# A change to a kernel

A Trainium2 kernel in raw Bass. Each change is traced through the code before it is run; then its result is given, and at the end why.

## The inputs

From the reference program:

~~~python
D_MODEL = 1024
BATCH = 1
SEQ = 1024
DEPTH = 1
PLE_DIM = 256
EXPAND = 2
D_MIX = EXPAND * D_MODEL
D_HGRN = D_MIX // 2
D_FOX = D_MIX - D_HGRN
HGRN_HEAD_DIM = 128
HGRN_HEADS = D_HGRN // HGRN_HEAD_DIM
FOX_HEAD_DIM = 64
FOX_HEADS = D_FOX // FOX_HEAD_DIM
HGRN_CHUNK = 32
FOX_BLOCK = 128
NORM_EPS = 1e-6
D_IN = 4 * D_HGRN + 4 * D_FOX + FOX_HEADS
SPLIT_POINTS = tuple(D_HGRN * j for j in range(1, 5)) + tuple(4 * D_HGRN + D_FOX * j for j in range(1, 5))
DEPTH_2 = 2
GRID_W = 64
CTX_LEN = 256
N_MIXERS = 2
HEAD_DIM = 64
N_HEADS = D_MODEL // HEAD_DIM
A_KV_HEADS = 4
A_GROUPS = N_HEADS // A_KV_HEADS
A_WINDOW = 128
A_BLOCK = 128
A_INNER = N_HEADS * HEAD_DIM
A_KV_DIM = A_KV_HEADS * HEAD_DIM
A_IN_DIM = 2 * A_INNER + 2 * A_KV_DIM
B_KH_MAX = 8
B_KW = 16
B_QW = 16
B_REG_W = 2 * B_KW
B_INNER = N_HEADS * HEAD_DIM
B_IN_DIM = 4 * B_INNER
ROPE_BASE = 10000.0
LN_EPS = 1e-5
NEG_INF = -1e30
DEEPNORM_ALPHA = (2.0 * DEPTH_2) ** 0.25
N_LAYERS_B = DEPTH_2 // 2
def setup_inputs(seed=0):
    out = dict(first_inputs(seed))
    for name, value in second_inputs(seed + 1).items():
        if name != "x":
            out[name + "_2"] = value
    return out
def setup_inputs(seed=0):
    import zlib
    import numpy as np
    out = dict(_drawn_inputs(seed))
    spreads = {}
    factors = {'b_ada_2': 8.0, 'a_sink_2': 45.56, 'b_rel_bias_2': 4.457, 'ctx_2': 2.828}
    for name, (base, spread) in spreads.items():
        noise = np.random.default_rng([zlib.crc32(name.encode()), seed]).standard_normal(out[name].shape)
        drawn = base * np.exp(spread * noise) if base else spread * noise
        out[name] = __import__('jax').numpy.asarray(drawn.astype(out[name].dtype))
    for name, factor in factors.items():
        out[name] = (out[name] * factor).astype(out[name].dtype)
    return out
~~~

## The kernel

This version passes the check below. Parts that the changes do not touch are left out, as marked.

~~~python
from contextlib import ExitStack
import numpy as np
import concourse.bass as bass
from concourse import mybir
F32 = mybir.dt.float32
F32R = mybir.dt.float32r
ALU = mybir.AluOpType
ACT = mybir.ActivationFunctionType
AX = mybir.AxisListType.X
ds = bass.ds
P = 128
T = 1024
D = 1024
C = 256
TC = T + C
KT = D // P
CH = 512
PLE = 256
HG = 8
PAIRS = 8
HD = 64
HGRN_CHUNK = 32
LEVELS = 7
GRID_W = 64
# ... lines 25 to 30 left out
K_ID, K_TRI, K_WIN, K_COL, K_ROW, K_END = 0, 128, 256, 256 + 640, 256 + 640 + 64, 256 + 640 + 64 + 9
# ... lines 32 to 38 left out
U_A_OUT = U_A + 20
# ... lines 40 to 43 left out
def build_program(nc, a, stop=99):
    ctx = ExitStack()
    def sb(name, shape, dt=F32, at=None):
        return (at or ctx).enter_context(nc.sbuf_tensor(name, shape, dt))
    def sem(name):
        return ctx.enter_context(nc.semaphore(name))
    with ctx:
        ps = ctx.enter_context(nc.psum_tensor("ps", [P, 8 * CH], F32))
        def bank(b, n=1):
            return ps[:, b * CH:(b + n) * CH]
# ... lines 54 to 57 left out
        ident = consts[:, K_ID:K_ID + P]
# ... lines 59 to 73 left out
        w_used = sem("w_used")
# ... lines 75 to 79 left out
        def project(pe, n, slot, hi, lo, chunks, done, tiles=range(KT), first=0, start=True, stop=True, last=True):
            pe.wait_ge(w_ready, n + 1)
            for c, (cols, out, waits) in enumerate(chunks):
                for s, v in waits:
                    pe.wait_ge(s, v)
                for i, k in enumerate(tiles):
                    for p, (w, u) in enumerate(((whi, hi), (whi, lo), (wlo, hi))):
                        mm = pe.matmul(out, w(slot, k), u[:, first + i, cols],
                                       start=start and i == 0 and p == 0,
                                       stop=stop and i == len(tiles) - 1 and p == 2)
                mm.then_inc(w_used if last and c == len(chunks) - 1 else done, 1)
# ... lines 91 to 222 left out
                def unit(j, b, waits):
                    project(pe, n + j, j % 2, u_hi, u_lo,
                            [(slice(c * CH, c * CH + CH), bank(b + c), waits if c == 0 else []) for c in range(2)],
                            h_chunk)
# ... lines 227 to 327 left out
        def hgrn_dve(dve):
# ... lines 329 to 340 left out
            with dve.Fori(0, HG) as h:
# ... lines 342 to 417 left out
                dve.tensor_tensor(o_n[:].rearrange("p (j t) -> p j t", t=P),
                                  bank(4, 2).rearrange("p (j t) -> p j t", t=P),
                                  rs8[:].unsqueeze(2).broadcast_to([P, 8, P]), ALU.mult).then_inc(h_on, 1)
                dve.wait_ge(h_y, h + 1)
                dve.scalar_tensor_tensor(o_n[:], bank(6, 2), head_vec[:, 0:1], silu_h[:],
                                         ALU.mult, ALU.mult).then_inc(h_yt, 1)
# ... lines 424 to 445 stand in the diff
                self.y_lo = sb(f"{name}_y_lo", [P, q_cols], F32R, area)
                self.scored = sem(f"{name}_scored")
# ... lines 448 to 491 stand in the diff
                            o = ps[:, (u % 2) * 2 * CH + pc:(u % 2) * 2 * CH + pc + n]
                            pe.matmul(o, q, k2a[u % 2][:, kc:kc + n], start=True, stop=False)
                            mm = pe.matmul(o, q, k2b[u % 2][:, kc:kc + n], start=False, stop=True)
# ... lines 495 to 598 stand in the diff
                for part, src in ((0, self.y_hi), (1, self.y_lo)):
                    act.dma_start(y_dram[part, ds(y_index, 1), :, 0:cols].rearrange("a p t -> (a p) t"),
                                  src[:].bitcast(F32)).then_inc(self.spilled, 16)
# ... lines 602 to 604 left out
                                  ALU.subtract).then_inc(self.lo_done, 1)
# ... lines 606 to 618 stand in the diff
        fb = sb("fb", [16, 1], at=ph3)
        nf_b = sb("nf_b", [P, 2, T], at=ph3)
# ... lines 621 to 632 left out
        f_lo = sem("f_lo")
        f_v = sem("f_v")
        f_g = sem("f_g")
        f_vt = sem("f_vt")
        f_vc = sem("f_vc")
# ... lines 638 to 648 left out
        def fz_act_part(act):
# ... lines 650 to 662 left out
            nc.scalar.activation(nf[r], nf[r], ACT.Ln, bias=1.0).then_inc(fz_act, 1)
            nc.scalar.activation(cond[:].rearrange("p a b -> p (a b)"), cond[:].rearrange("p a b -> p (a b)"),
                                 ACT.Silu).then_inc(cond_set, 1)
            act.wait_ge(fz_done, 1)
            act.dma_start(nf_dram, nf[r]).then_inc(nf_stored, 16)
# ... lines 668 to 675 stand in the diff
            r = slice(0, 16)
# ... lines 677 to 680 left out
        def fox_pe(pe):
            with pe.Fori(0, PAIRS) as it:
                n = it * 4 + U_FOX
                def unit(j, b, waits):
                    project(pe, n + j, j % 2, u_hi, u_lo,
                            [(slice(c * CH, c * CH + CH), bank(b + c), waits if c == 0 else []) for c in range(2)],
# ... lines 687 to 703 stand in the diff
                act.wait_ge(fox.shifted, it * fox.NA)
# ... lines 705 to 721 left out
                for hd in range(2):
                    for half in range(2):
                        ins = nc.scalar.copy(fx_k2a[hd][rows_of(half), :], bank(2, 2)[rows_of(hd)])
                ins.then_inc(f_hi, 1)
                load_ada(1)
                act.wait_ge(fox.chunk, it * 4 + 3)
                act.wait_ge(w_used, it * 4 + (U_FOX + 3))
# ... lines 729 to 739 stand in the diff
            dve.wait_ge(cond_set, 1)
            with dve.Fori(0, PAIRS) as it:
                dve.wait_ge(fox.turned, it * fox.NG)
# ... lines 743 to 809 left out
        def two_chunks(b, waits):
            return [(slice(c * CH, c * CH + CH), bank(b + c), waits if c == 0 else []) for c in range(2)]
        def out1_pe(pe):
            pe.wait_ge(y4_loaded, 16 * 32)
            with pe.Fori(0, KT // 2) as i:
                for m in range(2):
                    n = i * 4 + (U_OUT + 2 * m)
                    free = [(o_added, i * 2 + (m - 1))] if m else [(o_added, i * 2)]
                    project(pe, n, 0, y_hi, y_lo, two_chunks(2 * m, free), o_chunk, stop=False)
# ... lines 819 to 825 stand in the diff
            with act.Fori(0, KT // 2) as i:
# ... lines 827 to 932 left out
        class Layer:
# ... lines 934 to 975 left out
            def span(self, b, waits=()):
                return [(slice(t, t + n), ps[:, b * CH + t:b * CH + t + n], waits if t == 0 else [])
                        for t, n in self.chunks]
            def flat(self, b):
                return ps[:, b * CH:b * CH + self.cols]
            def pe(self, pe, mixer):
                pe.wait_ge(self.y_loaded, 16 * 2 * (self.base + KT))
                n = len(self.chunks)
                with pe.Fori(0, KT // 2) as i:
                    for m in range(2):
                        project(pe, i * 2 + (self.n_out + m), m, self.yh, self.yl,
                                self.span(3 * m, [(self.gated, i * 2 + (self.base + max(m - 1, 0)))]), self.chunk)
                for k in range(KT):
                    if k == 0:
                        pe.wait_ge(self.added, self.base + KT)
                    for t, w in self.chunks:
                        mm = pe.matmul(ps[:, t:t + w], ones_mean[:], self.h[:, k, t:t + w],
                                       start=k == 0, stop=k == KT - 1)
                mm.then_inc(self.mean_sum, 1)
                for k in range(KT):
                    pe.wait_ge(self.sq_set, self.base + k + 1)
                    for t, w in self.chunks:
                        mm = pe.matmul(ps[:, 3 * CH + t:3 * CH + t + w], ones_mean[:], self.sq[:, k % 2, t:t + w],
                                       start=k == 0, stop=k == KT - 1)
# ... lines 1000 to 1006 stand in the diff
                                      ).then_inc(self.y_loaded, 16)
# ... lines 1008 to 1055 left out
            def __init__(self, l, name, h_of, first=None):
                self.l, self.h_of = l, h_of
                self.area = ctx.enter_context(ExitStack())
                self.hi = sb(f"{name}_u_hi", [P, KT, TC], F32R, self.area)
                self.lo = sb(f"{name}_u_lo", [P, KT, TC], F32R, self.area)
                self.base = l * KT
                if first is None:
                    self.made = sem("u_made")
                    self.hi_set = sem("u_hi_set")
                    self.lo_set = sem("u_lo_set")
                else:
                    self.made, self.hi_set, self.lo_set = first.made, first.hi_set, first.lo_set
# ... lines 1068 to 1090 left out
        def window_block(b):
            if b >= 8:
                lo, hi = 0, 0
# ... lines 1094 to 1111 stand in the diff
        ph6.close()
        wa_shuf = wa.l[:].rearrange("p s w -> p (s w)")[:, 0:T]
# ... lines 1114 to 1118 left out
        a_lo = sem("a_lo")
        a_vt = sem("a_vt")
        a_vc = sem("a_vc")
        a_g = sem("a_g")
        def wa_pe(pe):
            pe.wait_ge(mod_a.lo_set, KT)
            with pe.Fori(0, 2) as j:
                def unit(i, b, waits):
# ... lines 1127 to 1133 stand in the diff
                mm.then_inc(a_vt, 1)
# ... lines 1135 to 1145 stand in the diff
            act.dma_start(rope[:], a["rope"]).then_inc(a_loaded, 16)
            act.dma_start(nsink[:], a["a_sink"].broadcast_to([P, 16])).then_inc(a_loaded, 16)
            with act.Fori(0, 2) as j:
                def copied(i, b, scale=1.0):
                    act.wait_ge(wa.chunk, j * 20 + 2 * (i + 1))
# ... lines 1151 to 1155 left out
                for kk in range(2):
                    for half in range(2):
                        ins = nc.scalar.copy(wa_k2a[kk][rows_of(half), :], wa.y[rows_of(kk), :])
                ins.then_inc(a_hi, 1)
                act.wait_ge(a_lo, j * 5 + 1)
# ... lines 1161 to 1170 stand in the diff
                    act.wait_ge(a_turned, j * 5 + (g + 2))
                    for hd in range(2):
                        ins = nc.scalar.copy(wa.q2[hd][rows_of(hd), :], wa.y[rows_of(hd), :])
                    ins.then_inc(a_hi, 1)
                    act.wait_ge(wa.chunk, j * 20 + 2 * (4 + 2 * g))
                    act.wait_ge(w_used, j * 10 + (U_A + 4 + 2 * g))
                    nc.scalar.activation(wa.silu[:], layer_a.flat(3), ACT.Silu).then_inc(a_g, 1)
                    wa.act(act, it)
                    wa.finish_act(act, it, it, TC)
# ... lines 1180 to 1191 stand in the diff
                def rotate(i, n, it):
                    dve.drain()
                    dve.wait_ge(wa.turned, it * wa.NG)
# ... lines 1195 to 1210 left out
                for g in range(4):
# ... lines 1212 to 1214 left out
                    for hd in range(2):
                        r = rows_of(hd)
                        ins = dve.tensor_tensor(wa.q2[hd][rows_of(1 - hd), :], wa.y[r, :],
                                                wa.q2[hd][r, :].bitcast(F32), ALU.subtract)
                    ins.then_inc(a_lo, 1)
                    dve.drain()
# ... lines 1221 to 1227 stand in the diff
                        return [(0, n + C, win[:, 3 * P - n:])]
                    wa.dve(dve, it, lambda u, nm: dve.tensor_copy(nm, head_sink[:, u % 2:u % 2 + 1]), masks)
                    wa.finish_dve(dve, it)
        mod_a.area.close()
        layer_a = Layer(0, "la", U_A_OUT, TC)
        mod_b = Modulated(1, "nb", lambda k, i: layer_a.h[:, k, T:TC] if i else layer_a.h[:, k, 0:T], mod_a)
# ... lines 1234 to 1236 left out
        def near_block(b):
            rs = min(max(2 * b - 4, 0), 8)
# ... lines 1239 to 1259 stand in the diff
        b_vt = sem("b_vt")
        b_vc = sem("b_vc")
        b_g = sem("b_g")
        layer_b = Layer(1, "lb", U_B_OUT, T, layer_a)
        def nb_pe(pe):
# ... lines 1265 to 1283 stand in the diff
            with act.Fori(0, PAIRS) as it:
                act.wait_ge(nb.shifted, it * nb.NA)
                for hd in range(2):
                    act.dma_start(nb_bias[:, hd, :], a["rel_bias"][ds(it * 2 + hd, 1)].rearrange("a p n -> (a p) n")
                                  ).then_inc(b_loaded, 16)
# ... lines 1289 to 1295 stand in the diff
                for hd in range(2):
                    for half in range(2):
                        ins = nc.scalar.copy(nb_k2a[hd][rows_of(half), :], layer_a.flat(3)[rows_of(hd)])
                ins.then_inc(b_hi, 1)
                act.wait_ge(nb.chunk, it * 6 + 5)
                act.wait_ge(w_used, it * 4 + (U_B + 3))
# ... lines 1302 to 1321 stand in the diff
                    rows = nb_bias[:, hd, :].rearrange("p (r c) -> p r c", c=GRID_W)
                    dve.tensor_tensor(rows, rows, consts[:, K_COL:K_COL + GRID_W].unsqueeze(1)
                                      .broadcast_to([P, 14, GRID_W]), ALU.add)
                dve.drain()
                for hd in range(2):
                    rows = nb_bias[:, hd, :].rearrange("p (r c) -> p r c", c=GRID_W)[:, 2:11, :]
                    dve.tensor_tensor(nb_mid[:, hd, C:].rearrange("p (r c) -> p r c", c=GRID_W), rows,
# ... lines 1329 to 1335 stand in the diff
                for hd in range(2):
                    for half in range(2):
                        ins = dve.tensor_tensor(nb_k2b[hd][rows_of(half), :], layer_a.flat(3)[rows_of(hd)],
                                                nb_k2a[hd][0:HD, :].bitcast(F32), ALU.subtract)
                ins.then_inc(b_lo, 1)
# ... lines 1341 to 1361 left out
        block = ctx.enter_context(nc.Block())
# ... lines 1363 to 1425 left out
def _unit(w, c0, width=P):
    cols = w[:, c0:c0 + width]
    if cols.shape[1] < width:
        cols = np.concatenate([cols, np.zeros((w.shape[0], width - cols.shape[1]), w.dtype)], 1)
# ... lines 1430 to 1434 left out
    wa, wao, wb, wbo = a_w_in_2[0], a_w_out_2[0], b_w_in_2[0], b_w_out_2[0]
# ... lines 1436 to 1472 left out
    first = np.clip(qc - 8, 0, GRID_W - 16)
# ... lines 1474 to 1518 left out
~~~

## The check

Each version is built for the chip and then run in the instruction-level simulator with its race detector on. The run must end, and the outputs must be finite and agree with the reference within bounds. A version can fail by a data race, a semaphore race, a deadlock, NaN or inf, wrong values, a read of memory that it has not written, or a refusal by the build. The simulator fills memory that was never written with NaN and refuses most reads of bytes that still belong to an earlier tile.

## Change 1, to the kernel above

~~~diff
--- before.py
+++ after.py
@@ -424,22 +424,16 @@
                 dve.wait_ge(h_hi, h + 1)
                 dve.tensor_tensor(yh_lo[:], o_n[:], yh_hi[:].bitcast(F32), ALU.subtract).then_inc(h_lo, 1)
         class Attention:
-            def __init__(self, name, blocks, halves, width, keys, q_cols, v_blocks, area):
+            def __init__(self, name, blocks, halves, width, keys, q_cols, area, ahead=2):
                 self.blocks, self.halves, self.name = blocks, halves, name
-                self.NA = 2 * len(blocks)
-                self.groups = []
-                for u in range(self.NA):
-                    n = len(blocks[u // 2]["chunks"])
-                    self.groups += [(u, c, min(c + 4, n)) for c in range(0, n, 4)]
-                self.NG = len(self.groups)
-                assert self.NG % 2 == 0
-                self.NH = len(halves)
+                self.NB, self.NA, self.NH = len(blocks), 2 * len(blocks), len(halves)
                 self.q2 = [sb(f"{name}_q2_{i}", [P, q_cols], F32R, area) for i in range(2)]
-                self.l = sb(f"{name}_l", [P, 2, width], at=area)
-                self.pt = sb(f"{name}_pt", [P, 2, CH], at=area)
+                self.l = sb(f"{name}_l", [P, 3, width], at=area)
+                self.pt = sb(f"{name}_pt", [P, 3, CH], at=area)
                 self.nm = sb(f"{name}_nm", [P, self.NA, 2], at=area)
-                self.o_s = sb(f"{name}_o", [P, CH], at=area)
-                self.r_s = sb(f"{name}_r", [P, CH], at=area)
+                self.rs = sb(f"{name}_rs", [P, self.NA], at=area)
+                self.ri = sb(f"{name}_ri", [P, self.NA], at=area)
+                self.o_tok = sb(f"{name}_o_tok", [P, self.NB, P], at=area)
                 self.silu = sb(f"{name}_silu", [P, q_cols], at=area)
                 self.y = sb(f"{name}_y", [P, q_cols], at=area)
                 self.y_hi = sb(f"{name}_y_hi", [P, q_cols], F32R, area)
@@ -448,44 +442,75 @@
                 self.shifted = sem(f"{name}_shifted")
                 self.exped = sem(f"{name}_exped")
                 self.turned = sem(f"{name}_turned")
-                self.out_of = [sem(f"{name}_copied_act"), sem(f"{name}_copied_dve")]
+                self.copied = {"act": sem(f"{name}_copied_act"), "dve": sem(f"{name}_copied_dve")}
                 self.valued = sem(f"{name}_valued")
                 self.left = sem(f"{name}_left")
-                self.gated = sem(f"{name}_gated")
                 self.hi_done = sem(f"{name}_hi_done")
                 self.lo_done = sem(f"{name}_lo_done")
                 self.spilled = sem(f"{name}_spilled")
                 self.chunk = sem(f"{name}_chunk")
-                self.steps = self.sequence()
-            def sequence(self):
-                steps, last = [("S", 0)], None
-                def value(g):
-                    steps.append(("V", g))
-                    u = self.groups[g][0]
-                    if g == self.NG - 1 or self.groups[g + 1][0] != u:
+                self.plan(ahead)
+            def plan(self, ahead):
+                self.groups, self.copier, self.place, self.v_place = [], [], [], []
+                self.steps = [("S", u) for u in range(min(ahead, self.NA))]
+                load, waiting, late = {"act": 0, "dve": 0}, [], []
+                def add(group, eng, cost):
+                    load[eng] += cost
+                    self.place.append(self.copier.count(eng))
+                    self.v_place.append(sum(g[0] == "P" for g in self.groups))
+                    self.groups.append(group)
+                    self.copier.append(eng)
+                    self.steps.append(("T", len(self.groups) - 1))
+                def value():
+                    g = waiting.pop(0)
+                    self.steps.append(("V", g))
+                    _, u, _, c1 = self.groups[g]
+                    if u % 2 and c1 == len(self.blocks[u // 2]["chunks"]):
+                        self.steps.append(("O", u // 2))
                         for hf, bs in enumerate(self.halves):
                             if u // 2 == bs[-1]:
-                                steps.append(("O", hf, u % 2))
-                                if u % 2:
-                                    steps.append(("F", hf))
-                for g, (u, c0, _) in enumerate(self.groups):
-                    if c0 == 0 and u + 1 < self.NA:
-                        steps.append(("S", u + 1))
-                    steps.append(("T", g))
-                    if last is not None:
-                        value(last)
-                    last = g
-                value(last)
-                return steps
-            def half_of(self, block):
-                return next(i for i, bs in enumerate(self.halves) if block in bs)
-            def pe(self, pe, it, k2a, k2b, v, before_scores, before_turn, before_value):
+                                late.append(hf)
+                for u in range(self.NA):
+                    if u + ahead < self.NA:
+                        self.steps.append(("S", u + ahead))
+                    blk = self.blocks[u // 2]
+                    n, w = len(blk["chunks"]), blk["width"]
+                    load["act"] += 200 + 0.83 * w
+                    load["dve"] += 250 + 1.04 * w + (100 if u % 2 else 0)
+                    for hf in [late.pop(0)] if late else []:
+                        add(("Y", hf), "dve", 60 + 1.04 * P * len(self.halves[hf]))
+                    parts = (n + 3) // 4
+                    if n > 2:
+                        parts = max(parts, 2)
+                    for i in range(parts):
+                        c0, c1 = n * i // parts, n * (i + 1) // parts
+                        cost = {"act": 190 + 0.83 * P * (c1 - c0), "dve": 70 + 1.04 * P * (c1 - c0)}
+                        eng = min(cost, key=lambda e: load[e] + cost[e])
+                        add(("P", u, c0, c1), eng, cost[eng])
+                        waiting.append(len(self.groups) - 1)
+                        if len(waiting) > 2:
+                            value()
+                while waiting:
+                    value()
+                for hf in late:
+                    add(("Y", hf), "dve", 0)
+                self.NG = len(self.groups)
+                self.NV = sum(g[0] == "P" for g in self.groups)
+                self.copies = {e: self.copier.count(e) for e in load}
+            def last_group(self, u):
+                return max(g for g, x in enumerate(self.groups) if x[0] == "P" and x[1] == u)
+            def all_copied(self, it):
+                return [(self.copied[e], it * self.copies[e]) for e in ("act", "dve")]
+            def group_copied(self, it, g):
+                e = self.copier[g]
+                return self.copied[e], it * self.copies[e] + (self.place[g] + 1)
+            def pe(self, pe, it, k2a, k2b, v, before):
                 for step in self.steps:
                     if step[0] == "S":
                         u = step[1]
                         blk = self.blocks[u // 2]
                         pe.wait_ge(self.shifted, it * self.NA + max(u - 1, 0))
-                        for s, w in before_scores(u):
+                        for s, w in before.get(step, []):
                             pe.wait_ge(s, w)
                         q = self.q2[u % 2][:, blk["b"] * P:(blk["b"] + 1) * P]
                         for pc, kc, n in blk["runs"]:
@@ -495,104 +520,107 @@
                         mm.then_inc(self.scored, 1)
                     elif step[0] == "T":
                         g = step[1]
-                        u, c0, c1 = self.groups[g]
-                        pe.wait_ge(self.exped, it * self.NA + (u + 1))
-                        pe.wait_ge(self.out_of[g % 2], it * (self.NG // 2) + g // 2)
-                        for s, w in before_turn(g):
+                        for s, w in [self.group_copied(it, g - 2)] if g >= 2 else self.all_copied(it):
                             pe.wait_ge(s, w)
-                        for c in range(c0, c1):
-                            pc, n, _ = self.blocks[u // 2]["chunks"][c]
-                            mm = pe.transpose(ps[0:n, (4 + g % 2) * CH + (c - c0) * P:(4 + g % 2) * CH + (c - c0 + 1) * P],
-                                              self.l[:, u % 2, pc:pc + n], ident)
+                        out = ps[:, (4 + g % 2) * CH:(5 + g % 2) * CH]
+                        if self.groups[g][0] == "P":
+                            _, u, c0, c1 = self.groups[g]
+                            pe.wait_ge(self.exped, it * self.NA + (u + 1))
+                            for s, w in before.get(step, []):
+                                pe.wait_ge(s, w)
+                            for c in range(c0, c1):
+                                pc, n, _ = self.blocks[u // 2]["chunks"][c]
+                                mm = pe.transpose(out[0:n, (c - c0) * P:(c - c0 + 1) * P],
+                                                  self.l[:, u % 3, pc:pc + n], ident)
+                        else:
+                            bs = self.halves[self.groups[g][1]]
+                            pe.wait_ge(self.left, it * self.NB + (bs[-1] + 1))
+                            for i, b in enumerate(bs):
+                                mm = pe.transpose(out[:, i * P:(i + 1) * P], self.o_tok[:, b, :], ident)
                         mm.then_inc(self.turned, 1)
                     elif step[0] == "V":
                         g = step[1]
-                        u, c0, c1 = self.groups[g]
-                        blk, hd = self.blocks[u // 2], u % 2
-                        pe.wait_ge(self.out_of[g % 2], it * (self.NG // 2) + (g // 2 + 1))
-                        hf = self.half_of(u // 2)
-                        if u // 2 == self.halves[hf][0] and c0 == 0:
-                            pe.wait_ge(self.left, it * (2 * self.NH) + max(2 * (hf - 1) + hd + 1, 0) if hf else
-                                       it * (2 * self.NH))
-                            for s, w in before_value(hf):
+                        _, u, c0, c1 = self.groups[g]
+                        b, hd = u // 2, u % 2
+                        blk = self.blocks[b]
+                        pe.wait_ge(*self.group_copied(it, g))
+                        if c0 == 0 and hd == 0:
+                            pe.wait_ge(self.left, it * self.NB + max(b - 1, 0))
+                            for s, w in before.get(("V", b), []):
                                 pe.wait_ge(s, w)
-                        o0 = (6 + hd) * CH + (u // 2 - self.halves[hf][0]) * P
+                        o0 = (6 + b % 2) * CH + hd * HD
+                        vals, cols = v[hd]
                         for c in range(c0, c1):
                             _, n, vb = blk["chunks"][c]
-                            mm = pe.matmul(ps[:, o0:o0 + P], v[hd][0:n, vb, :],
-                                           self.pt[0:n, g % 2, (c - c0) * P:(c - c0 + 1) * P],
-                                           start=c == 0, stop=c == len(blk["chunks"]) - 1)
+                            mm = pe.matmul(ps[:, o0:o0 + HD],
+                                           self.pt[0:n, self.v_place[g] % 3, (c - c0) * P:(c - c0 + 1) * P],
+                                           vals[0:n, vb, cols], start=c == 0, stop=c == len(blk["chunks"]) - 1)
                         mm.then_inc(self.valued, 1)
-            def last_group(self, u):
-                return max(g for g, x in enumerate(self.groups) if x[0] == u)
             def act(self, act, it):
                 for step in self.steps:
                     if step[0] == "S":
                         u = step[1]
                         w = self.blocks[u // 2]["width"]
                         act.wait_ge(self.shifted, it * self.NA + (u + 1))
-                        nc.scalar.activation(self.l[:, u % 2, 0:w], self.l[:, u % 2, 0:w], ACT.Exp, scale=-1.0,
-                                             bias=self.nm[:, u, 1:2]).then_inc(self.exped, 1)
-                    elif step[0] == "T" and step[1] % 2 == 0:
+                        nc.scalar.activation(self.l[:, u % 3, 0:w], self.l[:, u % 3, 0:w], ACT.Exp, scale=-1.0,
+                                             bias=self.nm[:, u, 1:2], accum_out=self.rs[:, u:u + 1]
+                                             ).then_inc(self.exped, 1)
+                    elif step[0] == "T" and self.copier[step[1]] == "act":
                         self.copy_group(act, it, step[1], nc.scalar.copy)
-                    elif step[0] == "O":
-                        hf, hd = step[1:]
-                        u = 2 * self.halves[hf][-1] + hd
-                        n = len(self.halves[hf]) * P
-                        act.wait_ge(self.valued, it * self.NG + (self.last_group(u) + 1))
-                        act.wait_ge(self.gated, it * self.NH + hf)
-                        o = ps[:, (6 + hd) * CH:(6 + hd) * CH + n]
-                        own, other = slice(hd * HD, hd * HD + HD), slice(HD - hd * HD, P - hd * HD)
-                        nc.scalar.copy(self.o_s[own, 0:n], o[own])
-                        nc.scalar.copy(self.r_s[own, 0:n], o[other]).then_inc(self.left, 1)
             def copy_group(self, eng, it, g, copy):
-                u, c0, c1 = self.groups[g]
+                _, u, c0, c1 = self.groups[g]
                 eng.wait_ge(self.turned, it * self.NG + (g + 1))
-                eng.wait_ge(self.valued, it * self.NG + max(g - 1, 0))
-                src = ps[:, (4 + g % 2) * CH:(4 + g % 2) * CH + CH]
-                full = [c for c in range(c0, c1) if self.blocks[u // 2]["chunks"][c][1] == P]
-                if len(full) < c1 - c0:
-                    n = self.blocks[u // 2]["chunks"][c1 - 1][1]
-                    k = (c1 - 1 - c0) * P
-                    ins = copy(self.pt[0:n, g % 2, k:k + P], src[0:n, k:k + P])
+                i = self.v_place[g]
+                eng.wait_ge(self.valued, it * self.NV + max(i - 2, 0))
+                n = self.blocks[u // 2]["chunks"][c1 - 1][1]
+                full = (c1 - c0 - (n < P)) * P
+                src = ps[:, (4 + g % 2) * CH:(5 + g % 2) * CH]
+                if n < P:
+                    ins = copy(self.pt[0:n, i % 3, full:full + P], src[0:n, full:full + P])
                 if full:
-                    ins = copy(self.pt[:, g % 2, 0:len(full) * P], src[:, 0:len(full) * P])
-                ins.then_inc(self.out_of[g % 2], 1)
+                    ins = copy(self.pt[:, i % 3, 0:full], src[:, 0:full])
+                ins.then_inc(self.copied[self.copier[g]], 1)
             def dve(self, dve, it, start, masks):
                 for step in self.steps:
                     if step[0] == "S":
                         u = step[1]
                         blk = self.blocks[u // 2]
-                        dve.wait_ge(self.turned, it * self.NG + (self.last_group(u - 2) + 1 if u >= 2 else 0))
+                        dve.wait_ge(self.turned, it * self.NG + (self.last_group(u - 3) + 1 if u >= 3 else 0))
                         dve.wait_ge(self.scored, it * self.NA + (u + 1))
                         start(u, self.nm[:, u, 0:1])
                         segs = masks(u)
                         dve.drain()
+                        p1 = (u % 2) * 2 * CH + blk["first"]
                         for i, (p0, n, mask) in enumerate(segs):
                             if i:
                                 dve.drain()
                             end = i == len(segs) - 1
                             ins = dve.tensor_tensor_reduce(
-                                self.l[:, u % 2, p0:p0 + n],
-                                ps[:, (u % 2) * 2 * CH + p0:(u % 2) * 2 * CH + p0 + n], mask, -1.0,
+                                self.l[:, u % 3, p0:p0 + n], ps[:, p1 + p0:p1 + p0 + n], mask, -1.0,
                                 self.nm[:, u, 0:1], ALU.add, ALU.min,
                                 self.nm[:, u, 1:2] if end else self.nm[:, u, 0:1])
                         ins.then_inc(self.shifted, 1)
-                    elif step[0] == "T" and step[1] % 2 == 1:
-                        self.copy_group(dve, it, step[1], dve.tensor_copy)
-                    elif step[0] == "F":
-                        hf = step[1]
-                        n = len(self.halves[hf]) * P
-                        t0 = self.blocks[self.halves[hf][0]]["b"] * P
+                    elif step[0] == "T" and self.copier[step[1]] == "dve":
+                        g = step[1]
+                        if self.groups[g][0] == "P":
+                            self.copy_group(dve, it, g, dve.tensor_copy)
+                            continue
+                        bs = self.halves[self.groups[g][1]]
+                        t0, n = self.blocks[bs[0]]["b"] * P, len(bs) * P
+                        dve.wait_ge(self.turned, it * self.NG + (g + 1))
+                        dve.tensor_tensor(self.y[:, t0:t0 + n], ps[:, (4 + g % 2) * CH:(4 + g % 2) * CH + n],
+                                          self.silu[:, t0:t0 + n], ALU.mult).then_inc(self.copied["dve"], 1)
+                    elif step[0] == "O":
+                        b = step[1]
+                        dve.wait_ge(self.valued, it * self.NV + (self.v_place[self.last_group(2 * b + 1)] + 1))
+                        dve.reciprocal(self.ri[:, 2 * b:2 * b + 2], self.rs[:, 2 * b:2 * b + 2])
                         dve.drain()
-                        dve.wait_ge(self.left, it * (2 * self.NH) + (2 * hf + 2))
-                        dve.reciprocal(self.r_s[:, 0:n], self.r_s[:, 0:n])
-                        dve.tensor_tensor(self.o_s[:, 0:n], self.o_s[:, 0:n], self.silu[:, t0:t0 + n], ALU.mult)
-                        dve.drain()
-                        dve.tensor_tensor(self.y[:, t0:t0 + n], self.o_s[:, 0:n], self.r_s[:, 0:n],
-                                          ALU.mult).then_inc(self.gated, 1)
+                        dve.tensor_tensor(self.o_tok[:, b, :].rearrange("p (h d) -> p h d", h=2),
+                                          ps[:, (6 + b % 2) * CH:(6 + b % 2) * CH + P].rearrange("p (h d) -> p h d", h=2),
+                                          self.ri[:, 2 * b:2 * b + 2].unsqueeze(2).broadcast_to([P, 2, HD]),
+                                          ALU.mult).then_inc(self.left, 1)
             def finish_act(self, act, it, y_index, cols):
-                act.wait_ge(self.gated, it * self.NH + self.NH)
+                act.wait_ge(self.copied["dve"], (it + 1) * self.copies["dve"])
                 act.wait_ge(self.spilled, it * 32)
                 nc.scalar.copy(self.y_hi[:], self.y[:]).then_inc(self.hi_done, 1)
                 act.wait_ge(self.lo_done, it + 1)
@@ -606,13 +634,18 @@
         def rows_of(hd):
             return slice(hd * HD, hd * HD + HD)
         ph3 = ctx.enter_context(ExitStack())
-        fox_blocks = [{"b": b, "width": (b + 1) * P,
-                       "runs": [(c, c, min(CH, (b + 1) * P - c)) for c in range(0, (b + 1) * P, CH)],
-                       "chunks": [(c * P, P, c) for c in range(b + 1)]} for b in range(8)]
-        fox = Attention("fox", fox_blocks, [[0, 1, 2, 3], [4, 5, 6, 7]], T, T, T, 8, ph3)
+        def fox_block(b):
+            w = (b + 1) * P
+            first = max(min(w, CH) if w <= CH else w // 2 // P * P, 2 * P)
+            runs = [(CH - first, 0, first)]
+            if w > first:
+                runs.append((CH, first, w - first))
+            return {"b": b, "width": w, "first": CH - first, "runs": runs,
+                    "chunks": [(c * P, P, c) for c in range(b + 1)]}
+        fox = Attention("fox", [fox_block(b) for b in range(8)], [[0, 1, 2, 3], [4, 5, 6, 7]], T, T, T, ph3)
         fx_k2a = [sb(f"fx_k2a{i}", [P, T], F32R, ph3) for i in range(2)]
         fx_k2b = [sb(f"fx_k2b{i}", [P, T], F32R, ph3) for i in range(2)]
-        fx_v = [sb(f"fx_v{i}", [P, 8, P], at=ph3) for i in range(2)]
+        fx_v = sb("fx_v", [P, 8, P], at=ph3)
         fx_vt = sb("fx_vt", [P, T], at=ph3)
         nf = sb("nf", [P, T], at=ph3)
         nf_t = sb("nf_t", [P, T], at=ph3)
@@ -668,8 +701,6 @@
             act.wait_ge(nf_stored, 16)
         def fz_dve(dve):
             dve.wait_ge(h_spill, 32 * HG)
-            for i in range(2):
-                dve.memset(fx_v[i][:], 1.0)
             dve.memset(nf_b[0:16, 0, :], 1.0)
             dve.drain().then_inc(area3, 1)
             dve.wait_ge(fz_act, 1)
@@ -687,17 +718,16 @@
                             fox.chunk)
                 unit(0, 0, [(fox.shifted, it * fox.NA), (fz_act, 1)])
                 unit(1, 2, [])
-                unit(2, 4, [(fox.out_of[i], it * (fox.NG // 2)) for i in range(2)])
-                unit(3, 0, [(f_lo, it * 2 + 1)])
+                unit(2, 4, fox.all_copied(it))
+                unit(3, 6, [(fox.left, it * fox.NB)])
                 pe.wait_ge(f_v, it + 1)
-                pe.wait_ge(fox.left, it * (2 * fox.NH))
                 for j in range(8):
-                    mm = pe.transpose(ps[:, 6 * CH + j * P:6 * CH + (j + 1) * P], fx_vt[:, j * P:(j + 1) * P], ident)
+                    mm = pe.transpose(ps[:, 4 * CH + j * P:4 * CH + (j + 1) * P], fx_vt[:, j * P:(j + 1) * P], ident)
                 mm.then_inc(f_vt, 1)
-                fox.pe(pe, it, fx_k2a, fx_k2b, fx_v,
-                       lambda u: [(f_lo, it * 2 + 2), (f_g, it + 1)] if u == 0 else [],
-                       lambda g: [],
-                       lambda hf: [(f_vc, it + 1)] if hf == 0 else [])
+                fox.pe(pe, it, fx_k2a, fx_k2b, [(fx_v, rows_of(hd)) for hd in range(2)],
+                       {("S", 0): [(f_lo, it * 2 + 2)],
+                        ("T", 0): [(f_vc, it + 1)],
+                        ("V", 0): [(f_g, it + 1)]})
         def fox_act(act):
             act.wait_ge(area3, 1)
             with act.Fori(0, PAIRS) as it:
@@ -729,11 +759,9 @@
                 nc.scalar.copy(fx_vt[:], bank(4, 2)).then_inc(f_v, 1)
                 act.wait_ge(fox.chunk, it * 4 + 4)
                 act.wait_ge(w_used, it * 4 + (U_FOX + 4))
-                nc.scalar.activation(fox.silu[:], bank(0, 2), ACT.Silu).then_inc(f_g, 1)
+                nc.scalar.activation(fox.silu[:], bank(6, 2), ACT.Silu).then_inc(f_g, 1)
                 act.wait_ge(f_vt, it + 1)
-                vt = bank(6, 2).rearrange("p (j t) -> p j t", t=P)
-                nc.scalar.copy(fx_v[0][:, :, 0:HD], vt[:, :, 0:HD])
-                nc.scalar.copy(fx_v[1][:, :, HD:P], vt[:, :, HD:P]).then_inc(f_vc, 1)
+                nc.scalar.copy(fx_v[:].rearrange("p j t -> p (j t)"), bank(4, 2)).then_inc(f_vc, 1)
                 fox.act(act, it)
                 fox.finish_act(act, it, it + 8, T)
         def fox_dve(dve):
@@ -819,7 +847,7 @@
                     project(pe, n + 1, 1, y_hi, y_lo, two_chunks(2 * m, []), o_chunk, first=KT, start=False)
         def out1_act(act):
             act.wait_ge(fox.spilled, 32 * PAIRS)
-            act.wait_ge(fox.valued, PAIRS * fox.NG)
+            act.wait_ge(fox.valued, PAIRS * fox.NV)
             for k in range(2 * KT):
                 for part, dst in ((0, y_hi), (1, y_lo)):
                     act.dma_start(dst[:, k, :].bitcast(F32), y_dram[part, k, :, 0:T]).then_inc(y4_loaded, 16)
@@ -1000,7 +1028,7 @@
                     mm.then_inc(self.sq_sum, 1)
             def act(self, act, mixer):
                 act.wait_ge(mixer.spilled, 32 * PAIRS)
-                act.wait_ge(mixer.valued, PAIRS * mixer.NG)
+                act.wait_ge(mixer.valued, PAIRS * mixer.NV)
                 for k in range(KT):
                     for part, dst in ((0, self.yh), (1, self.yl)):
                         act.dma_start(dst[:, k, :].bitcast(F32), y_dram[part, k, :, 0:self.cols]
@@ -1094,18 +1122,16 @@
             else:
                 lo, hi = max(b - 1, 0), min(b + 2, 8)
             n = (hi - lo) * P
-            runs = [(0, lo * P, n)] if n else []
-            for p0 in range(n, n + C, P if n % CH == 3 * P else C):
-                runs.append((p0, T + p0 - n, P if n % CH == 3 * P else C))
-            chunks = [(c * P, P, lo + c) for c in range(hi - lo)]
-            chunks += [(n + c * P, P, 8 + c) for c in range(2)] + [(n + C, 1, 10)]
-            return {"b": b, "width": n + C + 1, "runs": runs, "chunks": chunks, "lat": n}
+            runs = [(CH - n, lo * P, n)] if n else []
+            runs.append((CH, T, C))
+            chunks = [(c * P, P, lo + c) for c in range(hi - lo)] + [(n + c * P, P, 8 + c) for c in range(2)]
+            return {"b": b, "width": n + C + 1, "first": CH - n, "runs": runs, "chunks": chunks, "lat": n}
         ph6 = ctx.enter_context(ExitStack())
         wa = Attention("wa", [window_block(b) for b in range(10)], [[0, 1, 2, 3], [4, 5, 6, 7], [8, 9]],
-                       3 * P + C + 1, TC, TC, 11, ph6)
+                       3 * P + C + 1, TC, TC, ph6)
         wa_k2a = [sb(f"wa_k2a{i}", [P, TC], F32R, ph6) for i in range(2)]
         wa_k2b = [sb(f"wa_k2b{i}", [P, TC], F32R, ph6) for i in range(2)]
-        wa_v = [[sb(f"wa_v{i}{o}", [P, 11, P], at=ph6) for o in range(2)] for i in range(2)]
+        wa_v = sb("wa_v", [P, 10, P], at=ph6)
         rope = sb("rope", [P, 2, T], at=ph6)
         nsink = sb("nsink", [P, 16], at=ph6)
         head_sink = sb("head_sink", [P, 2], at=ph6)
@@ -1127,7 +1153,7 @@
                     project(pe, j * 10 + (U_A + i), i % 2, mod_a.hi, mod_a.lo,
                             layer_a.span(b, waits), wa.chunk)
                 unit(0, 0, [(wa.shifted, j * (4 * wa.NA))])
-                unit(1, 3, [(wa.out_of[i], j * (4 * wa.NG // 2)) for i in range(2)])
+                unit(1, 3, wa.all_copied(j * 4))
                 pe.wait_ge(a_copied, j * 6 + 2)
                 for t in range(10):
                     mm = pe.transpose(ps[:, t * P:(t + 1) * P], wa.y[:, t * P:(t + 1) * P], ident)
@@ -1135,11 +1161,10 @@
                 for g in range(4):
                     it = j * 4 + g
                     unit(2 + 2 * g, 0, [(wa.shifted, it * wa.NA), (a_vc, j + 1)])
-                    unit(3 + 2 * g, 3, [(wa.out_of[i], it * (wa.NG // 2)) for i in range(2)])
-                    wa.pe(pe, it, [wa_k2a[g // 2]] * 2, [wa_k2b[g // 2]] * 2, wa_v[g // 2],
-                          lambda u: [(a_lo, j * 5 + (g + 2)), (a_g, it + 1)] if u == 0 else [],
-                          lambda g: [],
-                          lambda hf: [])
+                    unit(3 + 2 * g, 3, wa.all_copied(it))
+                    wa.pe(pe, it, [wa_k2a[g // 2]] * 2, [wa_k2b[g // 2]] * 2, [(wa_v, rows_of(g // 2))] * 2,
+                          {("S", 0): [(a_lo, j * 5 + (g + 2))],
+                           ("T", 0): [(a_g, it + 1)]})
         def wa_act(act):
             act.wait_ge(mod_a.lo_set, KT)
             act.wait_ge(h_stored, 16 * (KT + 1))
@@ -1161,10 +1186,7 @@
                 copied(1, 3)
                 act.wait_ge(a_vt, j + 1)
                 vt = ps[:, 0:TC].rearrange("p (j t) -> p j t", t=P)
-                for kk in range(2):
-                    for o in range(2):
-                        ins = nc.scalar.copy(wa_v[kk][o][:, 0:10, rows_of(o)], vt[:, :, rows_of(kk)])
-                ins.then_inc(a_vc, 1)
+                nc.scalar.copy(wa_v[:], vt).then_inc(a_vc, 1)
                 for g in range(4):
                     it = j * 4 + g
                     copied(2 + 2 * g, 0, HD ** -0.5)
@@ -1180,12 +1202,6 @@
         def wa_dve(dve):
             dve.wait_ge(h_stored, 16 * (KT + 1))
             dve.wait_ge(a_loaded, 32)
-            for kk in range(2):
-                for o in range(2):
-                    v = wa_v[kk][o]
-                    dve.memset(v[:, 0:10, :], 1.0)
-                    dve.memset(v[0:1, 10, rows_of(o)], 0.0)
-                    dve.memset(v[0:1, 10, rows_of(1 - o)], 1.0)
             dve.tensor_scalar(nsink[:], nsink[:], -1.0, None, ALU.mult)
             dve.drain().then_inc(a_set, 1)
             with dve.Fori(0, 2) as j:
@@ -1221,7 +1237,7 @@
                     def masks(u):
                         blk = wa.blocks[u // 2]
                         b, n, w = blk["b"], blk["lat"], blk["width"]
-                        dve.tensor_copy(wa.l[:, u % 2, w - 1:w], head_sink[:, u % 2:u % 2 + 1])
+                        dve.tensor_copy(wa.l[:, u % 3, w - 1:w], head_sink[:, u % 2:u % 2 + 1])
                         win = consts[:, K_WIN:K_WIN + 3 * P + C]
                         if b == 7:
                             return [(0, n, win[:, 0:n]), (n, C, win[:, 3 * P:])]
@@ -1239,21 +1255,20 @@
             n = (9 if 2 <= b <= 5 else 8) * GRID_W
             chunks = [(c * P, P, 8 + c) for c in range(2)]
             chunks += [(C + c * P, min(P, n - c * P), rs // 2 + c) for c in range((n + P - 1) // P)]
-            return {"b": b, "width": C + n, "chunks": chunks, "first_row": rs - 2 * b,
+            return {"b": b, "width": C + n, "first": 0, "chunks": chunks, "first_row": rs - 2 * b,
                     "runs": [(0, T, C), (C, rs * GRID_W, CH - C), (CH, rs * GRID_W + CH - C, n + C - CH)]}
         ph7 = ctx.enter_context(ExitStack())
         nb = Attention("nb", [near_block(b) for b in range(8)], [[0, 1, 2, 3], [4, 5, 6, 7]],
-                       C + 9 * GRID_W, T, T, 10, ph7)
+                       C + 9 * GRID_W, T, T, ph7)
         nb_k2a = [sb(f"nb_k2a{i}", [P, TC], F32R, ph7) for i in range(2)]
         nb_k2b = [sb(f"nb_k2b{i}", [P, TC], F32R, ph7) for i in range(2)]
-        nb_v = [sb(f"nb_v{i}", [P, 10, P], at=ph7) for i in range(2)]
+        nb_v = sb("nb_v", [P, 10, P], at=ph7)
         nb_bias = sb("nb_bias", [P, 2, 14 * GRID_W], at=ph7)
         nb_mid = sb("nb_mid", [P, 2, C + 9 * GRID_W], at=ph7)
         ph7.close()
         mod_b.area.close()
         nb_vt = nb.l[:].rearrange("p s w -> p (s w)")[:, 0:TC]
         b_loaded = sem("b_loaded")
-        b_set = sem("b_set")
         b_hi = sem("b_hi")
         b_lo = sem("b_lo")
         b_v = sem("b_v")
@@ -1265,19 +1280,19 @@
             pe.wait_ge(mod_b.lo_set, 2 * KT)
             with pe.Fori(0, PAIRS) as it:
                 n = it * 4 + U_B
-                project(pe, n, 0, mod_b.hi, mod_b.lo, two_chunks(0, [(nb.shifted, it * nb.NA)]), nb.chunk)
-                project(pe, n + 1, 1, mod_b.hi, mod_b.lo,
-                        layer_a.span(3, [(nb.out_of[i], it * (nb.NG // 2)) for i in range(2)]), nb.chunk)
-                project(pe, n + 2, 0, mod_b.hi, mod_b.lo, layer_a.span(0, [(b_lo, it * 2 + 1)]), nb.chunk)
-                project(pe, n + 3, 1, mod_b.hi, mod_b.lo, two_chunks(3, [(b_lo, it * 2 + 2)]), nb.chunk)
+                project(pe, n, 0, mod_b.hi, mod_b.lo, two_chunks(6, [(nb.left, it * nb.NB)]), nb.chunk)
+                project(pe, n + 1, 1, mod_b.hi, mod_b.lo, layer_a.span(3, nb.all_copied(it)), nb.chunk)
+                project(pe, n + 2, 0, mod_b.hi, mod_b.lo, layer_a.span(0, [(nb.shifted, it * nb.NA)]), nb.chunk)
+                project(pe, n + 3, 1, mod_b.hi, mod_b.lo, two_chunks(6, [(b_lo, it * 2 + 1)]), nb.chunk)
+                pe.wait_ge(b_lo, it * 2 + 2)
                 pe.wait_ge(b_v, it + 1)
                 for t in range(10):
-                    mm = pe.transpose(ps[:, t * P:(t + 1) * P], nb_vt[:, t * P:(t + 1) * P], ident)
+                    mm = pe.transpose(ps[:, 3 * CH + t * P:3 * CH + (t + 1) * P], nb_vt[:, t * P:(t + 1) * P], ident)
                 mm.then_inc(b_vt, 1)
-                nb.pe(pe, it, nb_k2a, nb_k2b, nb_v,
-                      lambda u: [(b_vc, it + 1), (b_g, it + 1)] if u == 0 else [],
-                      lambda g: [],
-                      lambda hf: [])
+                nb.pe(pe, it, nb_k2a, nb_k2b, [(nb_v, rows_of(hd)) for hd in range(2)],
+                      {("S", 0): [],
+                       ("S", 1): [(b_vc, it + 1)],
+                       ("V", 0): [(b_g, it + 1)]})
         def nb_act(act):
             act.wait_ge(mod_b.lo_set, 2 * KT)
             act.wait_ge(b_stored, 16 * KT)
@@ -1289,7 +1304,7 @@
                 act.wait_ge(nb.chunk, it * 6 + 1)
                 act.wait_ge(w_used, it * 4 + (U_B + 1))
                 for hd in range(2):
-                    ins = nc.scalar.activation(nb.q2[hd][0:HD, :], bank(0, 2)[rows_of(hd)], ACT.Copy, scale=HD ** -0.5)
+                    ins = nc.scalar.activation(nb.q2[hd][0:HD, :], bank(6, 2)[rows_of(hd)], ACT.Copy, scale=HD ** -0.5)
                 ins.then_inc(b_hi, 1)
                 act.wait_ge(nb.chunk, it * 6 + 3)
                 act.wait_ge(w_used, it * 4 + (U_B + 2))
@@ -1302,20 +1317,16 @@
                 nc.scalar.copy(nb_vt, layer_a.flat(0)).then_inc(b_v, 1)
                 act.wait_ge(nb.chunk, it * 6 + 6)
                 act.wait_ge(w_used, it * 4 + (U_B + 4))
-                nc.scalar.activation(nb.silu[:], bank(3, 2), ACT.Silu).then_inc(b_g, 1)
+                nc.scalar.activation(nb.silu[:], bank(6, 2), ACT.Silu).then_inc(b_g, 1)
                 act.wait_ge(b_vt, it + 1)
-                vt = ps[:, 0:TC].rearrange("p (j t) -> p j t", t=P)
-                act.wait_ge(b_set, 1)
-                nc.scalar.copy(nb_v[0][:, :, 0:HD], vt[:, :, 0:HD])
-                nc.scalar.copy(nb_v[1][:, :, HD:P], vt[:, :, HD:P]).then_inc(b_vc, 1)
+                nc.scalar.copy(nb_v[:].rearrange("p j t -> p (j t)"), layer_a.flat(3)).then_inc(b_vc, 1)
                 nb.act(act, it)
                 nb.finish_act(act, it, it, T)
         def nb_dve(dve):
             dve.wait_ge(b_stored, 16 * KT)
             for hd in range(2):
-                dve.memset(nb_v[hd][:], 1.0)
                 dve.memset(nb_mid[:, hd, 0:C], 0.0)
-            dve.drain().then_inc(b_set, 1)
+            dve.drain()
             with dve.Fori(0, PAIRS) as it:
                 dve.wait_ge(b_loaded, it * 32 + 32)
                 for hd in range(2):
@@ -1329,7 +1340,7 @@
                                       consts[:, K_ROW:K_ROW + 9].unsqueeze(2).broadcast_to([P, 9, GRID_W]), ALU.add)
                 dve.wait_ge(b_hi, it * 2 + 1)
                 for hd in range(2):
-                    ins = dve.scalar_tensor_tensor(nb.q2[hd][HD:P, :], bank(0, 2)[rows_of(hd)], HD ** -0.5,
+                    ins = dve.scalar_tensor_tensor(nb.q2[hd][HD:P, :], bank(6, 2)[rows_of(hd)], HD ** -0.5,
                                                    nb.q2[hd][0:HD, :].bitcast(F32), ALU.mult, ALU.subtract)
                 ins.then_inc(b_lo, 1)
                 dve.wait_ge(b_hi, it * 2 + 2)
~~~

### Trace

1. The diff, hunk by hunk.
- `Attention.__init__`: `l` and `pt` get three slots, `rs`, `ri` and `o_tok` are new, `o_s`, `r_s` and `gated` go, and `copied` is one semaphore per engine.
- `plan`: builds steps S, T, V, O and Y groups, with `ahead=2`.
- `pe`: S keeps banks 0-3 and T banks 4-5. V writes bank 6+b%2 at column hd*64. `before` is now a dictionary keyed by step.
- `act`, `copy_group`, `dve`: Exp has `accum_out`. The copies wait on `valued`, O normalises into `o_tok`, and Y multiplies by `silu`.
- fox: new `runs`, `fx_v` a single tile, unit 3 in banks 6-7, V transposes in banks 4-5.
- `out1_act` and `Layer.act`: `NV` replaces `NG`.
- window: `runs` start at CH-n and CH, the sink chunk is dropped, `wa_v` is a single tile, and `a_g` moves from S0 to T0.
- near: unit banks move to 6-7, transposes to bank 3 onwards, `b_set` is removed, and the waits move.

2. Can a `pt` or `l` slot be overwritten early? In `plan`, a V is popped when three are waiting, so T of P-index i is followed by V of i-2. `copy_group` waits `valued` at `max(i - 2, 0)`: i=0 and i=2 give 0, i=3 gives 1 (V0 read slot 0), and i=10 gives 8 (V7 read slot 1 = 10%3). For `l`, DVE waits `turned` to `last_group(u - 3) + 1`: u=3 waits for u=0, and u=15 waits for u=12, both slot 0. At the next iteration `it * self.NG` covers everything. Both rings hold.

3. Can the copies deadlock? T g on PE waits for copy g-2. Copy g-2 needs V of P-index place-3, which stands earlier in PE's list. V g waits for copy g, whose T is earlier. A Y group waits on `left`, whose O was appended before Y, and DVE walks the same list. The counts `place + 1` are per engine and monotone. For g=0 and g=1, `all_copied(it)` covers either parity of NG. No cycle appears.

4. Two heads share one output bank. Head 0 of block b writes columns 0-63 and finishes (`stop`) before head 1 issues with `start=c == 0`. The Trainium skill's PSUM page says such a start clears bits over the bank and leaves the data, so head 0's result survives. Reuse: V for b=2, hd=0 waits `left` at 1, i.e. O(0), and b=7 waits at 6, i.e. O(5). Matmul shapes: `pt` [n,128] stationary and values [n,64] moving give [128,64], matching `rs` per query. PSUM reads are by DVE only, one PSUM tensor input each.

5. Are `rs` and the sink right? Exp covers 0:w, and for wa w=n+C+1 includes the column holding `head_sink`, so the accumulated sum holds the sink term. Its value row was zero, so dropping the chunk changes nothing. O reads `rs` after `valued`, which follows copy, `turned` and `exped`. `ri` is followed by a drain before use.

6. fox runs: w=128 gives first=256, run (256,0,256), with DVE reading only w from column 256. w=640 gives (256,0,256) and (512,256,384). w=896 gives 384 and 512. Each run stays in one bank and DVE's start CH-first matches. Bank hand-offs: unit 2 waits `all_copied`. Transposes into banks 4-5 wait `f_v`, and T0 waits `f_vc`. Unit 3 in banks 6-7 waits `left`, and V0 waits `f_g`. S0 waits `f_lo` at it*2+2, so banks 0-3 have been read. Each overwritten bank has its wait.

7. near: unit 0 (6-7) waits `left`. Unit 1 (3-5) waits `all_copied`, and the last copy implies `exped` and `shifted` for u=15, so bank 3 is free. Unit 3 (6-7) waits `b_lo` at it*2+1. The transposes cover banks 3-5 after `b_lo` at it*2+2. S0 uses banks 0-1, already read before `b_v`. S1 uses banks 2-3 and is keyed `("S", 1): [(b_vc, it + 1)]`, so ScalarE's read of bank 3 is over. `nb_mid` setup and its use are both on DVE with a drain.

8. window, the same question: who protects bank 3 before S1? `unit(3 + 2 * g, 3, wa.all_copied(it))` writes columns 1536 to 2815, banks 3, 4 and half of 5. ScalarE reads them with `nc.scalar.activation(wa.silu[:], layer_a.flat(3), ACT.Silu).then_inc(a_g, 1)`. The `steps` list starts S0, S1, then for u=0 S2, T0. The new dictionary is `("S", 0): [(a_lo, ...)]` and `("T", 0): [(a_g, it + 1)]`, with nothing at S1.

9. S1 with real numbers: u=1, block 0, lo=0, hi=2, n=256, runs (256,0,256) and (512,T,256). The base is (1%2)*2*CH = 1024, so the second run writes columns 1536 to 1791. That is bank 3, on the same bytes that Silu reads. At j=0, g=0, it=0, PE waits for S1 are `shifted` >= 0 and nothing else.

10. Does S0's wait order it indirectly? `a_lo` >= 2 comes from DVE's subtraction, which follows ScalarE's q2 copies, whose `a_hi` increment stands before the `wa.chunk` wait and the Silu. So `a_lo` orders only work earlier on ScalarE than Silu. The unchanged DVE lines around the rotation are partly left out; the printed PE list holds no other wait on ScalarE after Silu. ScalarE may finish Silu first in time, as DVE's subtractions are long, but no semaphore carries that fact to PE. The former code waited `(a_g, it + 1)` at u == 0, before any score. The same holds for every g and j.

11. Banks 4-5 are safe, since T0 waits `a_g`. S2 comes before T0 too, but uses banks 0-1. So bank 3 alone is exposed, by S1.

12. Space: fox gains 4 KiB in `l`, 2 KiB in `pt` and 4 KiB in `o_tok`, and loses 4 KiB in `o_s`/`r_s` and 4 KiB in `fx_v`, a small growth. The window area shrinks by four [11,128] tiles to one. `wa_shuf` and `nb_vt` still fit in the three-slot `l`.

13. Weighing: the rings, the shared bank, fox and near close. The remaining fault is PE's S1 write of bank 3 against ScalarE's Silu read of the same columns, unordered in every window iteration. A race detector that goes by ordering should report it whatever the timing. The forecast is a data race on PSUM.

Verdict before the run: it fails with a data race (chance of passing: 8 in 100).

### Result

The version failed with a data race.

~~~text
PsumBankConflict: PSUM bank conflict (core 0): Activation READ(ps) and the earlier PE WRITE(ps) both use PSUM bank 3, partitions 0-31, and nothing orders them: the earlier instruction is PE instruction #7250 and engine Activation is only synchronized with PE instructions through #7242.
Prior Instruction I-4407 :  PE Matmult out=[dt.float32@ps_set+1536:[[4096, 128], [1, 256]]] in=[dt.float32r@wa_k2b0_set+1024:[[1280, 128], [1, 256]], dt.float32r@wa_q2_1_set:[[1280, 128], [1, 128]]] start_tensor_calc=False stop_tensor_calc=True tile_size=(128, 128) tile_position=(0, 0)  update:S[wa_scored]++1
Current Instruction I-847 : ACT Activation wait:S[w_used]>=R[Activation_tmp_844] out=[dt.float32@wa_silu_set:[[1280, 128], [1, 1280]]] in=[dt.float32@ps_set+1536:[[4096, 128], [1, 1280]], 0, 1, 0] func=ActivationFunctionType.Silu  update:S[a_g]++1
~~~

## Trying a fix

Steps 8 to 10 found it: matmul #7250 is S1, since its operands are `wa_q2_1` and `wa_k2b0` from column 1024, and it updates `wa_scored`. It writes `ps` 1536 to 1791, inside the 1280 columns that Silu reads; `Activation` is synchronized only through #7242.

~~~diff
--- before.py
+++ after.py
@@ -1165,5 +1165,5 @@
                     wa.pe(pe, it, [wa_k2a[g // 2]] * 2, [wa_k2b[g // 2]] * 2, [(wa_v, rows_of(g // 2))] * 2,
                           {("S", 0): [(a_lo, j * 5 + (g + 2))],
-                           ("T", 0): [(a_g, it + 1)]})
+                           ("S", 1): [(a_g, it + 1)]})
         def wa_act(act):
             act.wait_ge(mod_a.lo_set, KT)
~~~

S1 is the first score step to touch bank 3, so waiting for `a_g` there orders Silu's read before it. S2 and T0 come later in PE's list, so banks 4 and 5 stay covered. Silu needs only projections already issued by PE, hence no new cycle; counts and space are unchanged. Fox and near already guard their first writes. The remaining risk is a later fault, perhaps at a left-out line, which this race hid. Chance of passing: 85 in 100.

The patched version passed the check.

The pass confirms that the key at `("S", 1)` closes the race, with no deadlock in the check; the patched version was not run on a chip. The patch cures the fault. It gives up S2's harmless overlap with Silu, as S2 follows S1. `("S", 0)` would also do, holding S0 as well. "Silu needs only projections" is too narrow: `act.wait_ge(a_turned, j * 5 + (g + 2))` also precedes it; likely S0's `a_lo` already follows that, but the DVE lines that would show it are partly left out.

## Why change 1 failed

A read of a PSUM bank and quadrant on one engine and a later write there by another need a wait, direct or through other waits, that carries the read's end to the writer, at or before the writer's first step there. The message reports a breach of this rule, and the Trainium skill's PSUM page agrees: a TensorE write and a ScalarE read on one bank and quadrant at once raise `PSUM_COLLISION` and can return wrong data.

Before the change, the `a_g` wait at u == 0 stood ahead of every score; the change moved it to T0, behind S1.

On a chip, the harm depends on the timing. Even without overlap in time, a write that lands first would feed scores to Silu.

The trace in hindsight. The forecast was right. Steps 8 to 10 decided it: step 9 has the columns of the write, and step 10 shows why `a_lo` does not carry the order.

Step 5 is false in "Its value row was zero, so dropping the chunk changes nothing". Row 10 also held 1.0 through `dve.memset(v[0:1, 10, rows_of(1 - o)], 1.0)`, which put the sink in the old denominator. The new `accum_out` over column w-1 replaces that, as the step's preceding sentence says.

Step 10 left a doubt over left-out DVE lines; the message settles it, since nothing orders the two accesses. Step 4's "PSUM reads are by DVE only" holds for the reads of the V results, but not for all: in `copy_group`, ScalarE also reads banks 4 and 5.

To carry over. When a wait moves later in an engine's list, take every access that the engine issues between the old and the new place, and ask whether it conflicts with the work that was awaited, in the same bytes or, in PSUM, in the same bank and quadrant. Where the awaited work is another engine's, each access that does needs a wait ahead of it to order it.
